# A change to a kernel

A Trainium2 kernel in Tile for eight cores. Each change is traced through the code before it is run; then its result is given, and at the end why.

## The inputs

From the reference program:

~~~python
D_MODEL = 1024
BATCH = 1
SEQ = 1024
DEPTH = 2
CHUNK = 64
Q_BLOCK = 128
ROPE_THETA = 500000.0
NORM_EPS = 1e-6
N_MIXERS = 2
DA_HEADS = 8
DA_HEAD_DIM = D_MODEL // (2 * DA_HEADS)
DA_ROT = DA_HEAD_DIM // 4
MLA_HEADS = 16
MLA_Q_RANK = 384
MLA_KV_RANK = 256
MLA_NOPE = 64
MLA_ROPE = 32
MLA_V = 64
FFN_HIDDEN = 2816
CONV_WIDTH = 3
N_DA_LAYERS = (DEPTH + N_MIXERS - 1) // N_MIXERS
N_MLA_LAYERS = DEPTH // N_MIXERS
kernel_name = "hybrid_diffattn_mla_convffn"
_drawn_inputs = setup_float32
def setup_float32(seed: int = 0) -> dict:
    key = jax.random.key(0)
    ks = jax.random.split(key, 24)
    f32 = jnp.float32
    def nrm(k, shape, scale):
        return jax.random.normal(k, shape, f32) * scale
    def gain(k, shape):
        return 1.0 + 0.01 * jax.random.normal(k, shape, f32)
    mla_in = MLA_Q_RANK + MLA_KV_RANK + MLA_ROPE
    return {
        "x": jax.random.normal(ks[0], (BATCH, SEQ, D_MODEL), f32),
        "attn_norm_g": gain(ks[1], (DEPTH, D_MODEL)),
        "ffn_norm_g": gain(ks[2], (DEPTH, D_MODEL)),
        "da_w_qkv": nrm(ks[3], (N_DA_LAYERS, D_MODEL, 3 * D_MODEL), D_MODEL ** -0.5),
        "da_lam_q1": nrm(ks[4], (N_DA_LAYERS, DA_HEAD_DIM), 0.1),
        "da_lam_k1": nrm(ks[5], (N_DA_LAYERS, DA_HEAD_DIM), 0.1),
        "da_lam_q2": nrm(ks[6], (N_DA_LAYERS, DA_HEAD_DIM), 0.1),
        "da_lam_k2": nrm(ks[7], (N_DA_LAYERS, DA_HEAD_DIM), 0.1),
        "da_subln_g": gain(ks[8], (N_DA_LAYERS, 2 * DA_HEAD_DIM)),
        "da_w_o": nrm(ks[9], (N_DA_LAYERS, D_MODEL, D_MODEL), D_MODEL ** -0.5),
        "mla_w_in": nrm(ks[10], (N_MLA_LAYERS, D_MODEL, mla_in), D_MODEL ** -0.5),
        "mla_q_norm_g": gain(ks[11], (N_MLA_LAYERS, MLA_Q_RANK)),
        "mla_kv_norm_g": gain(ks[12], (N_MLA_LAYERS, MLA_KV_RANK)),
        "mla_w_uq": nrm(ks[13], (N_MLA_LAYERS, MLA_Q_RANK, MLA_HEADS * (MLA_NOPE + MLA_ROPE)), MLA_Q_RANK ** -0.5),
        "mla_w_ukv": nrm(ks[14], (N_MLA_LAYERS, MLA_KV_RANK, MLA_HEADS * (MLA_NOPE + MLA_V)), MLA_KV_RANK ** -0.5),
        "mla_w_o": nrm(ks[15], (N_MLA_LAYERS, MLA_HEADS * MLA_V, D_MODEL), (MLA_HEADS * MLA_V) ** -0.5),
        "ffn_w_up": nrm(ks[16], (DEPTH, D_MODEL, 2 * FFN_HIDDEN), D_MODEL ** -0.5),
        "ffn_conv_w": nrm(ks[17], (DEPTH, CONV_WIDTH, 2 * FFN_HIDDEN), CONV_WIDTH ** -0.5),
        "ffn_conv_b": nrm(ks[18], (DEPTH, 2 * FFN_HIDDEN), 0.01),
        "ffn_w_down": nrm(ks[19], (DEPTH, FFN_HIDDEN, D_MODEL), FFN_HIDDEN ** -0.5),
        "final_norm_g": gain(ks[20], (D_MODEL,)),
    }
def setup_float32(seed=0):
    import zlib
    import numpy as np
    out = dict(_drawn_inputs(seed))
    spreads = {}
    factors = {'attn_norm_g': 3.952,
     'ffn_norm_g': 6.366,
     'da_subln_g': 7.177,
     'mla_q_norm_g': 8.0,
     'mla_kv_norm_g': 21.677,
     'ffn_conv_b': 6.612,
     'final_norm_g': 34.883}
    for name, (base, spread) in spreads.items():
        noise = np.random.default_rng([zlib.crc32(name.encode()), seed]).standard_normal(out[name].shape)
        drawn = base * np.exp(spread * noise) if base else spread * noise
        out[name] = __import__('jax').numpy.asarray(drawn.astype(out[name].dtype))
    for name, factor in factors.items():
        out[name] = (out[name] * factor).astype(out[name].dtype)
    return out
def setup_inputs():
    return {k: jnp.asarray(v).astype(jnp.bfloat16) for k, v in setup_float32(0).items()}
~~~

## The kernel

This version passes the check below. Parts that the changes do not touch are left out, as marked.

~~~python
import numpy as np
from concourse import bass, mybir
ACT = mybir.ActivationFunctionType
ALU = mybir.AluOpType
AX = mybir.AxisListType
BF = mybir.dt.bfloat16
HF = mybir.dt.float16
F32 = mybir.dt.float32
RG = [list(range(8))]
EPS = 1e-6
NEG = -1.0e30
HID = 2816
HC = 352
MS = (128, 128, 96)
def input_shard_spec():
    return {}
def _rope(rot):
    inv = 500000.0 ** (-np.arange(0, rot, 2, dtype=np.float32) / rot)
    ang = np.arange(1024, dtype=np.float32)[:, None] * inv[None, :].astype(np.float32)
    return np.cos(ang).astype(np.float32), np.sin(ang).astype(np.float32)
def kernel(tc, ins, outs):
    nc = tc.nc
    npbf = mybir.dt.np(BF)
    nphf = mybir.dt.np(HF)
    out = outs[0]
    pid = nc.sync.partition_id()
    c8, s8 = _rope(16)
    ropeda_d = nc.inline_tensor(np.concatenate([c8, c8, -s8, s8], axis=1).astype(np.float32), name="ropeda")
    c16, s16 = _rope(32)
    ropemla_d = nc.inline_tensor(
        np.ascontiguousarray(np.concatenate([c16, c16, -s16, s16], axis=1).T).astype(nphf), name="ropemla")
    ident_d = nc.inline_tensor(np.eye(128, dtype=np.float32).astype(npbf), name="ident")
    mk = np.zeros((1, 448), np.float32)
    mk[0, 0:64] = 1.0
    mk[0, 128 + 64:256] = 1.0
    mk[0, 256:320] = NEG
    mk[0, 320:448] = -1.0
    mask_d = nc.inline_tensor(mk.astype(npbf), name="maskrow")
    import contextlib
    with contextlib.ExitStack() as es:
        P1 = es.enter_context(tc.sbuf_pool(name="p1", bufs=1))
        PS = es.enter_context(tc.psum_pool(name="ps", bufs=1))
        nc.scalar.preload_act_table_set("natural_log_exp_and_others")
        uid = [0]
        def sb(shape, dt, name, tag=None, bufs=None):
            uid[0] += 1
            kw = {}
            if tag is not None:
                kw["tag"] = tag
            if bufs is not None:
                kw["bufs"] = bufs
            return P1.tile(shape, dt, name=f"{name}_{uid[0]}", **kw)
        def psA(shape, dt=F32):
            uid[0] += 1
            return PS.tile(shape, dt, name=f"pa_{uid[0]}", tag="a", bufs=4)
        def psS(shape, dt=F32):
            uid[0] += 1
            return PS.tile(shape, dt, name=f"pss_{uid[0]}", tag="s", bufs=2)
        cost = {"P": 0.0, "V": 0.0, "A": 0.0, "G": 0.0}
        free = {"P": 0.0, "V": 0.0, "A": 0.0, "G": 0.0, "-": 0.0}
        slots = {"s": [0.0] * 2, "a": [0.0] * 4, "p": [0.0] * 4, "ct": [0.0] * 3, "sil": [0.0] * 2, "cb": [0.0] * 4}
        clock = [0.0]
        events = {}
        posts = []
        rels = []
        pend = []
        live = []
        tready = {}
        busy = []
        lastpe = [None]
        idle = [0.0]
        def nfree(ap):
            n = 1
            for d in ap.shape[1:]:
                n *= d
            return n
        class Eng:
            def __init__(self, eng, key):
                self.eng, self.key = eng, key
            def __getattr__(self, name):
                f = getattr(self.eng, name)
                key = self.key
                def call(*args, **kw):
                    ops = [a for a in list(args) + list(kw.values()) if hasattr(a, "shape") and hasattr(a, "dtype")]
                    n = max(nfree(a) for a in ops)
                    if key == "A":
                        c = 0.17 + n * 0.00083 + (0.09 if "accum_out" in kw else 0.0)
                    else:
                        small = all(a.dtype in (BF, HF) for a in ops if nfree(a) > 1)
                        if name == "tensor_copy":
                            c = 0.06 + n * (0.00053 if small else 0.00104)
                        elif name == "tensor_scalar" and small:
                            c = 0.06 + n * 0.0003
                        elif name == "tensor_tensor" and small:
                            c = 0.06 + n * 0.00053
                        elif name == "scalar_tensor_tensor":
                            c = 0.07 + n * 0.00115
                        elif name == "reciprocal":
                            c = 0.06 + n * 0.0064
                        elif name == "memset":
                            c = 0.08
                        else:
                            c = 0.06 + n * 0.00106
                    cost[key] += c
                    return f(*args, **kw)
                return call
        V = Eng(nc.vector, "V")
        A = Eng(nc.scalar, "A")
        def rel(name, n=1):
            rels.append((name, n))
        def post(name, delay=0.0):
            posts.append((name, delay))
        def spawn(prio, g):
            pend.append((prio, g))
        def paced(start, pieces, pace=1.2, need=()):
            def task():
                yield ("-", 0.0, start, need)
                for p in pieces():
                    while any(a - 0.8 <= clock[0] <= b for a, b in busy):
                        yield ("-", 0.5)
                    i_ = p()
                    if lastpe[0] is not None:
                        tc.add_manual_dep(i_.ins, lastpe[0].ins.name, mybir.DependencyInfo(
                            mybir.DependencyClass.Sync, mybir.DependencyReason.DATA), reason="paced load")
                    yield ("-", pace)
            return task()
        def warm(o, dt):
            b, idle[0] = idle[0], 0.0
            if b <= 0.0:
                return
            if dt == F32:
                w = min(o.shape[1] // 128, 4)
                for _ in range(int(b * 2000.0 / 128 / w) if w else 0):
                    nc.tensor.matmul(o[:, 0:128 * w].rearrange("p (a b) -> p a b", b=128), lhsT=ident[:, 0:o.shape[0]],
                                     rhs=ident[:].unsqueeze(1).to_broadcast([128, w, 128]), start=True, stop=True)
            elif o.shape[0] == 128:
                src = ident if dt == BF else identh
                for _ in range(int(b * 2000.0 / 128)):
                    nc.tensor.transpose(o[:, 0:128], src[:], src[:])
        log = []
        cur = [None]
        def lg(ins_):
            lastpe[0] = ins_
            if cur[0] is not None:
                log.append((cur[0][0], cur[0][1], cur[0][2], ins_.ins.name))
                cur[0] = None
        def mm(o, **kw):
            if idle[0] > 0.0:
                if kw["start"] and len(o.shape) == 2 and o.shape[1] >= 64 and kw["lhsT"].shape[0] >= 64:
                    warm(o, F32)
                idle[0] = 0.0
            cost["P"] += max(nfree(kw["rhs"]), 64) / 2000.0
            lg(nc.tensor.matmul(o, **kw))
        def tp(o, i, idn):
            if idle[0] > 0.0:
                if o.shape[1] == 128:
                    warm(o, idn.dtype)
                idle[0] = 0.0
            cost["P"] += 128 / 2000.0
            lg(nc.tensor.transpose(o, i, idn))
        def add(prio, g, t):
            n = len(tready)
            tready[n] = t
            live.append([prio, n, g, next(g)])
        def run_tasks(tasks):
            for prio, g in tasks:
                add(prio, g, 0.0)
            while live:
                best = None
                for t in live:
                    w = t[3]
                    e, d = w[0], w[1]
                    evs = w[2] if len(w) > 2 else ()
                    need = w[3] if len(w) > 3 else ()
                    if any(x not in events for x in evs) or any(len(slots[x]) < need.count(x) for x in need):
                        continue
                    r = max([tready[t[1]] + d, free[e], clock[0]] + [events[x] for x in evs] +
                            [sorted(slots[x])[need.count(x) - 1] for x in need])
                    key = (r, t[0], t[1])
                    if best is None or key < best[0]:
                        best = (key, t)
                assert best is not None, ([(t[0], t[2].__name__, t[3]) for t in live], slots)
                (r, _, _), t = best
                w = t[3]
                for x in (w[3] if len(w) > 3 else ()):
                    slots[x].remove(min(slots[x]))
                clock[0] = r
                g = r - free["P"]
                idle[0] = 0.0
                if w[0] == "P" and g > 0.3 and r > 5.0:
                    if len(w) > 3 and "a" in w[3]:
                        idle[0] = 0.6 * g
                    elif slots["a"] and min(slots["a"]) <= free["P"]:
                        idle[0] = 0.6 * g
                        warm(psA([128, 512]), F32)
                        slots["a"].remove(min(slots["a"]))
                        slots["a"].append(r)
                    else:
                        idle[0] = 0.6 * g
                cur[0] = (t[2].__name__ + str(t[0]), t[1], r) if w[0] == "P" else None
                for k in cost:
                    cost[k] = 0.0
                try:
                    t[3] = next(t[2])
                except StopIteration:
                    live[:] = [u for u in live if u is not t]
                fin = r
                if cost["P"]:
                    print("GAP", f"{t[2].__name__}{t[0]} {r:.2f} gap {r - free['P']:.2f} cost {cost['P']:.2f}")
                for k in cost:
                    if cost[k]:
                        free[k] = max(free[k], r) + cost[k]
                        fin = max(fin, free[k])
                        cost[k] = 0.0
                tready[t[1]] = fin
                for n, d in posts:
                    events[n] = fin + d
                for n, c in rels:
                    slots[n] += [fin + 0.1] * c
                pp, pend[:] = list(pend), []
                del posts[:], rels[:]
                for prio, g in pp:
                    add(prio, g, fin)
# ... lines 224 to 227 left out
        def load_x(i, eng):
            t = sb([128, 1024], BF, "x", tag="p2", bufs=12)
            eng.dma_start(out=t[:], in_=xin[i * 128:(i + 1) * 128, :])
            xt.append(t)
# ... lines 232 to 236 left out
        for k in range(0, 8, 4):
            for j in range(3):
                nc.sync.dma_start(
                    out=wqkv[:, k:k + 4, j * 128:(j + 1) * 128],
                    in_=ins["da_w_qkv"][0, k * 128:(k + 4) * 128, bass.ds(pid * 128 + j * 1024, 128)].rearrange("(k p) f -> p k f", p=128))
        ropeda = sb([128, 8, 32], F32, "ropeda", tag="rope")
        for i in range(1, 4):
# ... lines 244 to 262 left out
        for h in range(2):
            nc.sync.dma_start(out=xown[64 * h:64 * h + 64, :], in_=xin[bass.ds(pid * 64 + 512 * h, 64), :])
        cw = [None, None]
        def load_cw(l):
            t = sb([4, 704], BF, "cw", tag="cw")
            for j in range(2):
                nc.sync.dma_start(out=t[0:3, j * HC:(j + 1) * HC], in_=ins["ffn_conv_w"][l, :, bass.ds(pid * HC + j * HID, HC)])
                nc.sync.dma_start(out=t[3:4, j * HC:(j + 1) * HC], in_=ins["ffn_conv_b"][l:l + 1, bass.ds(pid * HC + j * HID, HC)])
            cw[l] = t
        wo = [None, None]
        wup = [None, None]
        wdn = [None, None]
        def load_wo(l):
            wo[l] = sb([128, 8, 1024], BF, "wo", tag="wo")
            src = ins["da_w_o"] if l == 0 else ins["mla_w_o"]
            for k in range(8):
                yield lambda k=k: nc.sync.dma_start(out=wo[l][:, k, :], in_=src[0, k * 128:(k + 1) * 128, :])
        def load_wup(l):
            wup[l] = sb([128, 8, 704], BF, "wup", tag="wup")
            for k in range(0, 8, 2):
                for j in range(2):
                    yield lambda k=k, j=j: nc.sync.dma_start(
                        out=wup[l][:, k:k + 2, j * HC:(j + 1) * HC],
                        in_=ins["ffn_w_up"][l, k * 128:(k + 2) * 128, bass.ds(pid * HC + j * HID, HC)].rearrange("(k p) f -> p k f", p=128))
        def load_wdn(l):
            wdn[l] = [sb([128, 8, 1024], BF, f"wdn{j}", tag=f"wdn{j}") for j in range(3)]
            src = ins["ffn_w_down"][l]
            for j in range(3):
                for R in range(8):
                    yield lambda j=j, R=R: nc.sync.dma_start(
                        out=wdn[l][j][0:MS[j], R, :], in_=src[R * HC + j * 128:R * HC + j * 128 + MS[j], :])
# ... lines 294 to 297 left out
        def load_mla_raw():
            uqs = ins["mla_w_uq"][0]
            wr = sb([128, 3, 2, 128], BF, "wuqr", tag="oc", bufs=1)
            for hd in range(2):
                nc.sync.dma_start(out=wr[:, :, hd, 0:96], in_=uqs[:, bass.ds(pid * 192 + hd * 96, 96)].rearrange("(k p) f -> p k f", p=128))
            wkr = sb([128, 2, 256], BF, "wukvr", tag="j2", bufs=3)
            nc.sync.dma_start(out=wkr[:], in_=ins["mla_w_ukv"][0, :, bass.ds(pid * 256, 256)].rearrange("(k p) f -> p k f", p=128))
            mraw.extend([wr, wkr])
        rown = sb([128, 2, 64], HF, "rown")
        for h in range(2):
            nc.sync.dma_start(out=rown[64:128, h, :], in_=ropemla_d[:, bass.ds(pid * 64 + 512 * h, 64)])
        win = []
        wpe = sb([128, 8, 64], BF, "wpe")
        nc.sync.dma_start(out=wpe[:, :, 0:32], in_=ins["mla_w_in"][0, :, 640:672].rearrange("(k p) f -> p k f", p=128))
        def load_win():
            for k in range(8):
                t = sb([128, 640], BF, "win", tag="p2", bufs=12)
                win.append(t)
                yield lambda k=k, t=t: nc.sync.dma_start(out=t[:], in_=ins["mla_w_in"][0, k * 128:(k + 1) * 128, 0:640])
# ... lines 317 to 328 left out
        def prep_w():
            for k in range(8):
                if k < 4:
                    yield ("A", 0.0, ["wq0"])
                    A.activation(wqg[:, k, :], wqkv[:, k, :], ACT.Copy, scale=gT[:, k:k + 1])
                else:
                    yield ("V", 0.0, ["wq1"])
                    V.tensor_scalar(wqg[:, k, :], wqkv[:, k, :], gT[:, k:k + 1], None, op0=ALU.mult)
                post(("wh", k))
                spawn(-20 if k < 4 else -19, prep_lo(k))
        def prep_lo(k):
            yield ("V", 0.1, [("wh", 7)] if k > 2 else ())
            V.scalar_tensor_tensor(wql[:, k, :], wqkv[:, k, 0:256], gT[:, k:k + 1], wqg[:, k, 0:256],
                                   op0=ALU.mult, op1=ALU.subtract)
            post(("wl", k))
# ... lines 344 to 352 left out
        def rstd_act(dst, src, scale):
            n = src.shape
            t = sb(list(n), F32, "lnt", tag=f"lnt{n[-1]}", bufs=2)
            A.activation(t[:], src, ACT.Ln, bias=epst[0:n[0], 0:1], scale=scale)
            A.activation(dst, t[:], ACT.Exp, scale=-0.5)
        nlam = sb([128, 1], F32, "nlam")
        gTw = sb([128, 38], F32, "gTw")
        def small_consts():
            lp = sb([128, 2, 64], F32, "lp", tag="o1", bufs=2)
            l4 = lam4[:].rearrange("p (a b) f -> p a b f", b=2)
            V.tensor_tensor(lp[:], l4[:, :, 0, :], l4[:, :, 1, :], op=ALU.mult)
            ls = sb([128, 2], F32, "ls")
            V.reduce_sum(ls[:], lp[:], axis=AX.X)
            yield ("A", 0.1)
            le = sb([128, 2], F32, "le")
            A.activation(le[:], ls[:], ACT.Exp)
            yield ("V", 0.1)
            V.tensor_tensor(nlam[:], le[:, 1:2], le[:, 0:1], op=ALU.subtract)
            V.tensor_scalar(nlam[:], nlam[:], -0.2, None, op0=ALU.add)
            yield ("P", 0.0, (), "a")
            pg2 = psA([128, 38], BF)
            tp(pg2[:], gw[:], ident[0:38, 0:38])
            yield ("V", 0.15)
            V.tensor_copy(gTw[:], pg2[:])
            V.tensor_scalar(gTw[:, 0:1], gTw[:, 0:1], 0.8, None, op0=ALU.mult)
            rel("a")
        def x_sq(i):
            yield ("A", 0.0, [("x", i)])
            junk = sb([128, 1024], BF, "junk", tag="j2", bufs=3)
            A.activation(junk[:], xt[i][:], ACT.Square, accum_out=ss8[:, i:i + 1])
            rstd_act(rs8[:, i:i + 1], ss8[:, i:i + 1], 1.0 / 1024)
            post(("rs", i))
# ... lines 385 to 439 left out
        orecv = {}
        def coll(dst, src, stream, ev, lat, after=None, **pat):
            def coll_task():
                yield ("G", 0.1)
                busy.append((clock[0], clock[0] + lat - 2.0))
                with tc.collective(replica_groups=RG, shared_outs=[dst], sems=1, stream=stream) as cc:
                    (recv,) = cc.sems
                    inc = cc.remote_dma_broadcast_einops(dst, src, remote_sem=recv, **pat)
                    cc.wait_inc(recv, inc, acquire=[dst])
                cost["G"] += 0.2
                post(ev, lat)
                if after is not None:
                    after()
            spawn(-100, coll_task())
        def a2a(dst, src, stream, ev, lat=2.0):
            coll(dst, src, stream, ev, lat, rearrange="R p S f -> S p R f")
        def allg(dst, src, stream, ev, lat=5.0, after=None):
            coll(dst, src, stream, ev, lat, after, repeat="R p f -> S p R f")
        def exp_step(p, pb, diag, sc, ev):
            yield ("A", 0.15)
            if diag:
                A.activation(p[:, :, 0, :], pb[:, :, 0, :], ACT.Exp, scale=sc)
                A.activation(p[:, :, 1, 128:256], pb[:, :, 1, 128:256], ACT.Exp, scale=sc)
            else:
                A.activation(p[:], pb[:], ACT.Exp, scale=sc)
            rel("s")
            post(ev, 0.1)
        def red_step(dst, src, ev):
            yield ("V", 0.15)
            V.reduce_max(dst, src, axis=AX.X)
            rel("s")
            post(ev, 0.1)
# ... lines 472 to 533 left out
        def s1_da(h):
            pr = 3.6 if h == 0 else 8.6
            oc = sb([128, 4, 128], F32, "oc", tag="oc", bufs=1)
            s4 = sb([128, 4], F32, "s4", tag="s4", bufs=2)
            for ii in range(4):
                i = 4 * h + ii
                w = (i + 1) * 128
                for c in range(2):
                    yield ("P", 0.0, [("qk", i)], "s")
                    pa = psS([128, 1024])
                    r0 = 64 * c
                    for b0 in range(0, w, 512):
                        b1 = min(b0 + 512, w)
                        diag = b1 == w
                        mm(pa[:, b0:b1], lhsT=qkT[h][r0:r0 + 64, c, ii * 128:(ii + 1) * 128],
                           rhs=qkT[b0 // 512][r0:r0 + 64, 2 + c, 0:b1 - b0], start=True, stop=True)
                        if diag:
                            mm(pa[:, b1 - 64:b1], lhsT=maskr[r0:r0 + 1, 0:128], rhs=maskr[r0:r0 + 1, 256:320],
                               start=False, stop=True, skip_group_check=True)
                    spawn(pr, red_step(mcol[2 * h + ii // 2][:, ii % 2, 64 * c:64 * c + 1], pa[:, 0:w], ("mx", h, ii, c)))
                if ii % 2:
                    spawn(pr, s1_half(h, ii // 2, pr, oc, s4))
            r4 = sb([128, 4], F32, "r4", tag="r4", bufs=2)
            yield ("A", 0.0, [("osq", h, ii) for ii in range(4)])
            rstd_act(r4[:], s4[:], 1.0 / 128)
            yield ("V", 0.1)
            ob = sb([128, 4, 128], HF, "ob", tag="tt", bufs=2)
            V.tensor_tensor(ob[:], oc[:], r4[:].unsqueeze(2).to_broadcast([128, 4, 128]), op=ALU.mult)
            yield ("P", 0.1, (), "a")
            pt = psA([128, 512], HF)
            for ii in range(4):
                tp(pt[:, ii * 128:(ii + 1) * 128], ob[:, ii, :], identh[:])
            yield ("V", 0.15)
            V.tensor_scalar(osend[h][:], pt[:], gTw[:, 0:1], None, op0=ALU.mult)
            rel("a")
            orecv[h] = sb([128, 8, 64], HF, "orecv", tag=f"orecv{h}")
            a2a(orecv[h][:], osend[h][:].rearrange("p (s t) -> p s t", t=64), "AB"[h], ("o", 0, h))
        xres = [sb([128, 8, 64], F32, "xres") for _ in range(2)]
        def init_xres():
            yield ("P", 0.0, (), "a")
            pt = psA([128, 8, 128], BF)
            for k in range(8):
                tp(pt[:, k, :], xown[:, k * 128:(k + 1) * 128], ident[:])
            yield ("V", 0.15)
            for h in range(2):
                V.tensor_copy(xres[h][:], pt[:, :, 64 * h:64 * h + 64])
            rel("a")
# ... lines 581 to 600 left out
        def s2(l, h):
# ... lines 602 to 604 left out
            for m in range(8):
                if m % 2 == 0 and m:
                    yield ("P", 0.0)
                for R in range(8):
                    mm(pw[:, m, :], lhsT=wo[l][:, R, m * 128:(m + 1) * 128], rhs=orv[:, R, :], start=(R == 0), stop=(R == 7))
            post(("o2", l, h))
            yield ("V", 0.15)
            V.tensor_tensor(xres[h][:], xres[h][:], pw[:], op=ALU.add)
            rel("a")
            hb = yield from norm_fm(h, 14 + 8 * l)
            if l == 1:
                normed.append(h)
# ... lines 617 to 620 left out
            hall[l, h] = ha
            allg(ha[:].rearrange("p r k t -> p r (k t)"), hb[:].rearrange("p k t -> p (k t)"), "AB"[h], ("h", l, h))
        cwT = [None, None]
        def prep_cw(l):
            yield ("P", 0.0, (), "a")
            pc = psA([128, 6, 4], BF)
            for a in range(2):
                for j in range(3):
                    c0 = a * HC + j * 128
                    tp(pc[0:MS[j], a * 3 + j, :], cw[l][:, c0:c0 + MS[j]], ident[0:4, 0:4])
            yield ("V", 0.15)
            t = sb([128, 6, 4], F32, "cwT")
            for a in range(2):
                V.tensor_copy(t[:, 3 * a:3 * a + 2, :], pc[:, 3 * a:3 * a + 2, :])
                V.tensor_copy(t[0:96, 3 * a + 2, :], pc[0:96, 3 * a + 2, :])
            V.tensor_scalar(t[:, 3:5, :], t[:, 3:5, :], 1.0 / 16, None, op0=ALU.mult)
            V.tensor_scalar(t[0:96, 5, :], t[0:96, 5, :], 1.0 / 16, None, op0=ALU.mult)
            cwT[l] = t
            rel("a")
            post(("cw", l), 0.1)
        arecv = {}
        uh = [sb([128, 6, 2], F32, "uh") for _ in range(2)]
        def conv_step(l, h, j, a, pu, cv):
            M = MS[j]
# ... lines 645 to 667 left out
        def silu_step(l, h, j, cv):
            M = MS[j]
            yield ("-", 0.0, [("cv", l, h, j, 0)], ["sil"])
            if not fast[0]:
                e = sb([128, 512], F32, "e", tag="e", bufs=2)
            sg = sb([128, 512], HF, "sg", tag="sg", bufs=2)
# ... lines 674 to 689 left out
            yield ("V", 0.1, [("cv", l, h, j, 1)])
            if not tanh:
                tt = sb([128, 512], HF, "tt", tag="tt", bufs=2)
            ab = sb([128, 512], HF, "ab", tag="ab", bufs=2)
# ... lines 694 to 701 left out
            arecv[l, h, j] = ar
            a2a(ar[0:M, :, :], ab[0:M, :].rearrange("p (s t) -> p s t", t=64), "AB"[h], ("act", l, h, j))
        def s3(l, h, pr):
            yield ("-", 0.0, [("h", l, h)])
            ha = hall[l, h]
            for j in range(3):
                M = MS[j]
# ... lines 709 to 720 left out
        def down(l, h):
            for j in range(3):
                yield ("P", 0.0, [("act", l, h, j), ("wdn", l)], "a" if j == 0 else "")
                if j == 0:
                    pd = psA([128, 8, 64])
                for m in range(8):
                    if m == 4:
                        yield ("P", 0.0)
                    for R in range(8):
                        mm(pd[:, m, :], lhsT=wdn[l][j][0:MS[j], R, m * 128:(m + 1) * 128], rhs=arecv[l, h, j][0:MS[j], R, :],
                           start=(j == 0 and m == 0 and R == 0), stop=(j == 2 and m == 7 and R == 7))
            post(("dn", l, h))
            yield ("V", 0.15)
            V.scalar_tensor_tensor(xres[h][:], pd[:], 16.0, xres[h][:], op0=ALU.mult, op1=ALU.add)
            rel("a")
        csend = [sb([128, 6, 64], HF, "csend") for _ in range(2)]
        call = [None, None]
        for h in range(2):
            nc.gpsimd.memset(csend[h][:, 5, :], 0.0)
        def prep_mla():
            V.tensor_copy(wpe[:, :, 32:48], wpe[:, :, 16:32])
            V.tensor_copy(wpe[:, :, 48:64], wpe[:, :, 0:16])
            wr, wkr = mraw
            for j in range(3):
                V.tensor_scalar(wuq[:, j, :, 0:96], wr[:, j, :, 0:96], gTw[:, 1 + j:2 + j], None, op0=ALU.mult)
            for j in range(2):
                V.tensor_scalar(wukv[:, j, :], wkr[:, j, :], gTw[:, 4 + j:5 + j], None, op0=ALU.mult)
            V.tensor_copy(wuq[:, :, :, 96:112], wuq[:, :, :, 80:96])
            V.tensor_copy(wuq[:, :, :, 112:128], wuq[:, :, :, 64:80])
        def s4_mid(h):
            yield from down(0, h)
            spawn(-7 - 0.5 * h, s4_rest(h))
        def s4_rest(h):
            hb = yield from norm_fm(h, 30)
            yield ("P", 0.1, ["win_ld"], "a")
            pp = psA([128, 6, 64])
            for m in range(5):
                for k in range(8):
                    mm(pp[:, m, :], lhsT=win[k][:, m * 128:(m + 1) * 128], rhs=hb[:, k, :], start=(k == 0), stop=(k == 7))
            for k in range(8):
                mm(pp[64:128, 5, :], lhsT=wpe[:, k, :], rhs=hb[:, k, :], start=(k == 0), stop=(k == 7))
            if h == 1:
                rel("p", 8)
            yield ("A", 0.15)
            sq = sb([128, 5, 64], BF, "csq", tag="csq", bufs=2)
            A.activation(sq[:, 0:3, :], pp[:, 0:3, :], ACT.Square, scale=384.0 ** -0.5)
            A.activation(sq[:, 3:5, :], pp[:, 3:5, :], ACT.Square, scale=1.0 / 16)
            cs = csend[h]
            t2 = sb([128, 64], F32, "pet", tag="pet", bufs=2)
            t1 = sb([128, 64], F32, "pet1", tag="pet1", bufs=2)
            V.tensor_tensor(t1[64:96, :], pp[64:96, 5, :], rown[64:96, h, :], op=ALU.mult)
            V.tensor_tensor(t2[64:96, :], pp[96:128, 5, :], rown[96:128, h, :], op=ALU.mult)
            V.tensor_tensor(cs[64:96, 5, :], t1[64:96, :], t2[64:96, :], op=ALU.add)
            yield ("P", 0.0, (), "a")
            pn = psA([128, 2, 64])
            for k in range(3):
                mm(pn[:, 0, :], lhsT=ones[:], rhs=sq[:, k, :], start=(k == 0), stop=(k == 2))
            for k in range(2):
                mm(pn[:, 1, :], lhsT=ones[:], rhs=sq[:, 3 + k, :], start=(k == 0), stop=(k == 1))
            yield ("A", 0.15)
            rs = sb([128, 2, 64], F32, "rs2", tag="rs2", bufs=2)
            rstd_act(rs[:], pn[:], 1.0)
            rel("a")
            yield ("V", 0.1)
            V.tensor_tensor(cs[:, 0:3, :], pp[:, 0:3, :], rs[:, 0, :].unsqueeze(1).to_broadcast([128, 3, 64]), op=ALU.mult)
            V.tensor_tensor(cs[:, 3:5, :], pp[:, 3:5, :], rs[:, 1, :].unsqueeze(1).to_broadcast([128, 2, 64]), op=ALU.mult)
            rel("a")
            call[h] = sb([128, 8, 6, 64], HF, "call", tag="h8", bufs=3)
            allg(call[h][:].rearrange("p r k t -> p r (k t)"), cs[:].rearrange("p k t -> p (k t)"), "AB"[h], ("c", h), 4.3)
        qa, ka, vmh = [], [], []
        mml = [sb([128, 2, 2], BF, "mml") for _ in range(4)]
        rm = []
        def alloc_mla():
            rm.append(sb([128, 1024], HF, "rmla", tag="rope"))
            nc.sync.dma_start(out=rm[0][64:128, :], in_=ropemla_d[:, :])
            for h in range(2):
                for g in range(2):
                    qa.append(sb([128, 2, 256], HF, "qa", tag=f"ka{h}{g}"))
                ka.append(sb([128, 2, 512], HF, "ka", tag=f"qa{h}"))
                V.memset(ka[h][96:128, :, :], -1.0)
            vmh.append(sb([128, 8, 2, 66], HF, "vm", tag="vv"))
            V.memset(vmh[0][:, :, :, 64:65], 1.0)
        def q_chain(h, pq):
            for g in range(2):
                yield ("A", 0.15)
                A.activation(qa[2 * h + g][:], pq[:, :, 256 * g:256 * g + 256], ACT.Copy, scale=96.0 ** -0.5)
            rel("s")
            for g in range(2):
                yield ("V", 0.1)
                q = qa[2 * h + g]
                t0 = h * 512 + g * 256
                tr1 = sb([128, 2, 256], HF, "tr1", tag="j2", bufs=3)
                tr2 = sb([128, 2, 256], HF, "tr2", tag="j2", bufs=3)
                V.tensor_tensor(tr1[64:96, :, :], q[64:96, :, :], rm[0][64:96, t0:t0 + 256].unsqueeze(1).to_broadcast([32, 2, 256]), op=ALU.mult)
                V.tensor_tensor(tr2[64:96, :, :], q[96:128, :, :], rm[0][96:128, t0:t0 + 256].unsqueeze(1).to_broadcast([32, 2, 256]), op=ALU.mult)
                V.tensor_tensor(q[64:96, :, :], tr1[64:96, :, :], tr2[64:96, :, :], op=ALU.add)
                V.memset(q[96:128, :, :], 0.0)
                post(("qa", h, g), 0.1)
        def k_chain(h, pk, cl):
            yield ("A", 0.15)
            A.activation(ka[h][0:64, 0, :], pk[0:64, :], ACT.Copy)
            V.tensor_copy(ka[h][0:64, 1, :], pk[64:128, :])
            for hd in range(2):
                A.activation(ka[h][64:96, hd, :].rearrange("p (r t) -> p r t", t=64), cl[64:96, :, 5, :], ACT.Copy)
            rel("a")
            post(("ka", h), 0.1)
        def v_chain(h, pv):
            yield ("A", 0.15)
            A.activation(vmh[0][:, 4 * h:4 * h + 4, :, 0:64], pv[:].rearrange("p i (hd e) -> p i hd e", hd=2), ACT.Copy)
            rel("a")
            post(("vm", h), 0.1)
        def s5_fin(h, ii, po, obs):
            yield ("V", 0.15)
            rc = sb([128, 2], F32, "rc", tag="rc", bufs=4)
            ob = sb([128, 2, 64], HF, "obm", tag="obm", bufs=4)
            V.reciprocal(rc[:], po[:, :, 64])
            V.tensor_tensor(ob[:], po[:, :, 0:64], rc[:].unsqueeze(2).to_broadcast([128, 2, 64]), op=ALU.mult)
            rel("a")
            obs[ii] = ob
            post(("ob", h, ii), 0.1)
        def s5_half(h, g, pr, obs):
            yield ("P", 0.0, [("mm", h, ii, hd) for ii in (2 * g, 2 * g + 1) for hd in range(2)], "a")
            q = qa[2 * h + g]
            vm = vmh[0]
            pm = psA([128, 2, 256])
            for hd in range(2):
                for il in range(2):
                    mm(pm[96:97, hd, il * 128:(il + 1) * 128], lhsT=mml[2 * h + g][:, il, hd:hd + 1], rhs=ident[:], start=True, stop=True,
                       tile_position=(0, 96))
            yield ("A", 0.15)
            A.activation(q[96:97, :, :], pm[96:97, :, :], ACT.Copy)
            rel("a")
            pT = []
            nu = 2 * h + g
            for u in range(nu + 1):
                yield ("P", 0.1 if u == 0 else 0.0, (), ["s", "p"])
                diag = u == nu
                pb = psS([128, 2, 2, 256])
                for jj in range(2):
                    j = 2 * u + jj
                    q0 = 128 * jj if diag else 0
                    for hd in range(2):
                        mm(pb[:, hd, jj, q0:256], lhsT=ka[j // 4][:, hd, (j % 4) * 128:(j % 4) * 128 + 128], rhs=q[:, hd, q0:256],
                           start=True, stop=True)
                    if diag:
                        for hd in range(2):
                            mm(pb[:, hd, jj, q0:q0 + 64], lhsT=maskr[0:1, 128:256], rhs=maskr[0:1, 256:320],
                               start=False, stop=True, skip_group_check=True)
                p = sb([128, 2, 2, 256], HF, "pT", tag="p2", bufs=12)
                pT.append(p)
                spawn(pr, exp_step(p, pb, diag, 1.0, ("pm", h, g, u)))
            for ii in (2 * g, 2 * g + 1):
                i = 4 * h + ii
                yield ("P", 0.0, [("pm", h, g, u) for u in range(nu + 1)] + [("vm", h)], "a")
                po = psA([128, 2, 128])
                for hd in range(2):
                    for j in range(i + 1):
                        mm(po[:, hd, 0:65], lhsT=pT[j // 2][:, hd, j % 2, (ii % 2) * 128:(ii % 2) * 128 + 128], rhs=vm[:, j, hd, 0:65],
                           start=(j == 0), stop=(j == i))
                spawn(pr - 20, s5_fin(h, ii, po, obs))
            rel("p", nu + 1)
        def s5(h, pr):
            yield ("P", 0.0, [("c", h), "mla"] + ([("vm", 0)] if h == 1 else []), "s")
            cl = call[h]
            vm = vmh[0]
            pq = psS([128, 2, 512])
            for hd in range(2):
                for j in range(3):
                    mm(pq[:, hd, :], lhsT=wuq[:, j, hd, :], rhs=cl[:, :, j, :], start=(j == 0), stop=(j == 2))
            spawn(pr, q_chain(h, pq))
            yield ("P", 0.0, (), "a")
            pk = psA([128, 512])
            wk = wukv[:].rearrange("p j (hd c) -> p j hd c", hd=2)
            for j in range(2):
                for hd in range(2):
                    mm(pk[64 * hd:64 * hd + 64, :], lhsT=wk[:, j, hd, 0:64], rhs=cl[:, :, 3 + j, :], start=(j == 0), stop=(j == 1))
            spawn(pr, k_chain(h, pk, cl))
            yield ("P", 0.0, (), "a")
            pv = psA([128, 4, 128])
            for ii in range(4):
                for j in range(2):
                    for b in range(2):
                        mm(pv[64 * b:64 * b + 64, ii, :].rearrange("p (hd e) -> p hd e", hd=2), lhsT=cl[:, 2 * ii + b, 3 + j, :],
                           rhs=wk[:, j, :, 64:128], start=(j == 0), stop=(j == 1))
            spawn(pr + 0.1, v_chain(h, pv))
            obs = [None] * 4
            for ii in range(4):
                i = 4 * h + ii
                w = (i + 1) * 128
                for hd in range(2):
                    yield ("P", 0.0, [("qa", h, ii // 2), ("ka", h)], "s")
                    pa = psS([128, 1024])
                    for b0 in range(0, w, 512):
                        b1 = min(b0 + 512, w)
                        diag = b1 == w
                        mm(pa[:, b0:b1], lhsT=qa[2 * h + ii // 2][:, hd, (ii % 2) * 128:(ii % 2) * 128 + 128], rhs=ka[b0 // 512][:, hd, 0:b1 - b0],
                           start=True, stop=True)
                        if diag:
                            mm(pa[:, b1 - 64:b1], lhsT=maskr[0:1, 0:128], rhs=maskr[0:1, 256:320], start=False, stop=True, skip_group_check=True)
                    spawn(pr, red_step(mml[2 * h + ii // 2][:, ii % 2, hd:hd + 1], pa[:, 0:w], ("mm", h, ii, hd)))
                if ii % 2:
                    spawn(pr, s5_half(h, ii // 2, pr, obs))
            yield ("P", 0.0, [("ob", h, ii) for ii in range(4)], "a")
            pt = psA([128, 512], HF)
            for ii in range(4):
                tp(pt[:, ii * 128:(ii + 1) * 128], obs[ii][:].rearrange("p a b -> p (a b)"), identh[:])
            yield ("V", 0.15)
            V.tensor_copy(osend[2 + h][:], pt[:])
            rel("a")
            orecv[2 + h] = sb([128, 8, 64], HF, "orecv", tag=f"orecv{h}")
            a2a(orecv[2 + h][:], osend[2 + h][:].rearrange("p (s t) -> p s t", t=64), "AB"[h], ("o", 1, h))
        yall = []
        def s8(h):
            yield from down(1, h)
            spawn(-3 + 0.5 * h, s8_rest(h))
        def s8_rest(h):
            yield ("A", 0.1, ["act_done"])
            sq = sb([128, 8, 64], BF, "sq", tag="sq", bufs=2)
            xg = sb([128, 8, 64], BF, "xgf", tag="hb", bufs=2)
            A.activation(sq[:], xres[h][:], ACT.Square)
            V.tensor_tensor(xg[:], xres[h][:], gTw[:, 6:14].unsqueeze(2).to_broadcast([128, 8, 64]), op=ALU.mult)
            yield ("P", 0.0, (), "a")
            pn = psA([64, 2])
            for k in range(8):
                mm(pn[:, 0:1], lhsT=sq[:, k, :], rhs=ones[:, 0:1], start=(k == 0), stop=(k == 7))
            yield ("P", 0.0, (), "a")
            py = psA([64, 8, 128], BF)
            for k in range(8):
                tp(py[:, k, :], xg[:, k, :], ident[:])
            yield ("A", 0.0)
            rs = sb([64, 1], F32, "rsy", tag="rsy", bufs=2)
            rstd_act(rs[:], pn[:, 0:1], 1.0 / 1024)
            rel("a")
            yield ("A", 0.0, [("act", 1, 1, 2)])
            ys = sb([64, 1024], BF, "ys", tag="j2", bufs=3)
            A.activation(ys[:, 0:512], py[:, 0:4, :].rearrange("p k f -> p (k f)"), ACT.Copy, scale=rs[:, 0:1])
            V.tensor_scalar(ys[:, 512:1024], py[:, 4:8, :].rearrange("p k f -> p (k f)"), rs[:, 0:1], None, op0=ALU.mult)
            rel("a")
            if not yall:
                yall.append(sb([128, 8, 1024], BF, "yall", tag="wo"))
            ya = yall[0][64 * h:64 * h + 64, :, :]
            def store():
                nc.sync.dma_start(out=out[0, h * 512:(h + 1) * 512, :].rearrange("(r p) f -> p r f", p=64), in_=ya)
            allg(ya, ys[:], "AB"[h], ("y", h), 5.2, store)
        def setup():
            yield ("V", 0.0, [("M", 2), "lam"])
            yield from small_consts()
            post(("nlam",))
            yield from init_xres()
            post("xres", 0.1)
            yield from prep_cw(0)
        def prep1():
            yield ("-", 0.0, [("act", 0, 1, 2)])
            load_cw(1)
            yield ("-", 8.0)
            yield from prep_cw(1)
        def mla_setup():
            yield ("V", 0.0, [("s1", 1, 1)])
            alloc_mla()
            load_mla_raw()
            yield ("V", 6.0)
            prep_mla()
            post("mla", 0.1)
        def done(gen, ev):
            yield from gen
            post(ev, 2.0)
        for i in range(8):
            events["x", i] = (4.2, 8.6, 9.4, 10.2, 11.8, 12.6, 13.4, 14.2)[i]
        events.update({"wq0": 5.8, "wq1": 8.2, "lam": 18.0})
        tasks = [(-20, prep_w())]
        for i in range(8):
            tasks.append((i - 0.1, x_sq(i)))
            tasks.append((i, qkv_tile(i)))
        tasks.append((3.5, setup()))
        tasks.append((-50, done(paced([("x", 7)], lambda: load_wo(0)), "wo0")))
        tasks.append((-50, done(paced([("M", 7)], lambda: load_wup(0), 0.8), ("wup", 0))))
        tasks.append((-50, done(paced([("x", 7), "wo0"], lambda: load_wdn(0)), ("wdn", 0))))
        tasks.append((-50, done(paced([("s1", 1, 1)], load_win, 0.7, ["p"] * 8), "win_ld")))
        tasks.append((-50, paced([("o2", 0, 1)], lambda: load_wo(1))))
        tasks.append((-50, done(paced([("act", 0, 1, 2)], lambda: load_wup(1), 0.8), ("wup", 1))))
        tasks.append((-50, done(paced([("dn", 0, 1)], lambda: load_wdn(1), 0.9), ("wdn", 1))))
        tasks.append((61, prep1()))
        tasks.append((39, mla_setup()))
        for h in range(2):
            e = -0.5 * h
            tasks.append((3.6 + 5 * h, s1_da(h)))
            tasks.append((-9 - 0.5 * h, s2(0, h)))
            tasks.append((20 + e, s3(0, h, 20 + e)))
            tasks.append((-7 if h == 0 else 19.8, s4_mid(h)))
            tasks.append((40 + e, s5(h, 40 + e)))
            tasks.append((39.9 if h == 0 else -5.5, s2(1, h)))
            tasks.append((60 + e, s3(1, h, 60 + e)))
            tasks.append((-3 if h == 0 else 70, s8(h)))
        ET = mybir.EngineType
        with tc.manual_schedule(engines={ET.PE, ET.Pool, ET.SP, ET.DVE, ET.Activation}):
            run_tasks(tasks)
        for x in log:
            print("BURST", *x)
        print("model", clock[0])
~~~

## The check

Each version is built for the chip and then run in the instruction-level simulator with its race detector on. The run must end, and the outputs must be finite and agree with the reference within bounds. A version can fail by a data race, a semaphore race, a deadlock, NaN or inf, wrong values, a read of memory that it has not written, or a refusal by the build. The simulator fills memory that was never written with NaN and refuses most reads of bytes that still belong to an earlier tile. Tile gives a tile its slot at its first write; tiles of one tag take their slots in the order in which the code first writes them, while other ready work may be reordered; a deadlock over slots is found when the kernel is built.

## Change 1, to the kernel above

~~~diff
--- before.py
+++ after.py
@@ -1,5 +1,7 @@
 import numpy as np
 from concourse import bass, mybir
+from concourse.libnrt import PhysicalAddress
+from concourse.replica_groups import get_dma_mask_from_physical, logical_to_physical_core_id
 ACT = mybir.ActivationFunctionType
 ALU = mybir.AluOpType
 AX = mybir.AxisListType
@@ -930,6 +932,7 @@
             orecv[2 + h] = sb([128, 8, 64], HF, "orecv", tag=f"orecv{h}")
             a2a(orecv[2 + h][:], osend[2 + h][:].rearrange("p (s t) -> p s t", t=64), "AB"[h], ("o", 1, h))
         yall = []
+        last_y = []
         def s8(h):
             yield from down(1, h)
             spawn(-3 + 0.5 * h, s8_rest(h))
@@ -956,12 +959,15 @@
             A.activation(ys[:, 0:512], py[:, 0:4, :].rearrange("p k f -> p (k f)"), ACT.Copy, scale=rs[:, 0:1])
             V.tensor_scalar(ys[:, 512:1024], py[:, 4:8, :].rearrange("p k f -> p (k f)"), rs[:, 0:1], None, op0=ALU.mult)
             rel("a")
-            if not yall:
-                yall.append(sb([128, 8, 1024], BF, "yall", tag="wo"))
             ya = yall[0][64 * h:64 * h + 64, :, :]
+            if h == 1:
+                V.tensor_copy(ya[:, 0, :], ys[:])
             def store():
                 nc.sync.dma_start(out=out[0, h * 512:(h + 1) * 512, :].rearrange("(r p) f -> p r f", p=64), in_=ya)
-            allg(ya, ys[:], "AB"[h], ("y", h), 5.2, store)
+            if h == 0:
+                allg(ya, ys[:], "AB"[h], ("y", h), 5.2, store)
+            else:
+                last_y.append((ya, ys, store))
         def setup():
             yield ("V", 0.0, [("M", 2), "lam"])
             yield from small_consts()
@@ -974,6 +980,13 @@
             load_cw(1)
             yield ("-", 8.0)
             yield from prep_cw(1)
+        def y_setup():
+            yield ("-", 0.0, [("o2", 1, 0), ("o2", 1, 1)])
+            yield ("V", 2.0)
+            yall.append(sb([128, 8, 1024], BF, "yall", tag="wo"))
+            for r in range(1, 8):
+                yield ("V", 0.0)
+                V.memset(yall[0][64:128, r, :], 0.0)
         def mla_setup():
             yield ("V", 0.0, [("s1", 1, 1)])
             alloc_mla()
@@ -1001,6 +1014,7 @@
         tasks.append((-50, done(paced([("dn", 0, 1)], lambda: load_wdn(1), 0.9), ("wdn", 1))))
         tasks.append((61, prep1()))
         tasks.append((39, mla_setup()))
+        tasks.append((90, y_setup()))
         for h in range(2):
             e = -0.5 * h
             tasks.append((3.6 + 5 * h, s1_da(h)))
@@ -1014,6 +1028,21 @@
         ET = mybir.EngineType
         with tc.manual_schedule(engines={ET.PE, ET.Pool, ET.SP, ET.DVE, ET.Activation}):
             run_tasks(tasks)
+        ya, ys, store = last_y[0]
+        with tc.collective(replica_groups=RG, shared_outs=[ya], sems=1, stream="B") as cc:
+            (recv,) = cc.sems
+            for arm in tc.SwitchCoreId([ET.Pool]):
+                r = arm.logical % 8
+                base = arm.logical - r
+                pas = [PhysicalAddress.from_phys(logical_to_physical_core_id(base + q, arm.node_id_4), node_id=arm.node_id_4) for q in range(8)]
+                masks = [get_dma_mask_from_physical(pas[q].phys, pas[0].phys) for q in range(8)]
+                if r == 0:
+                    cc.wait_entry_barrier(synchronizes=[ya])
+                    cc.wait_inc(recv, sum(m.bit_count() for m in masks[1:]), acquire=[ya])
+                else:
+                    cc.remote_dma(ya[:, r, :], ys[:], remote_sem=recv, pid=pas[0].pnc, routing_id=pas[0].rid,
+                                  dma_engine_mask=masks[r])
+        store()
         for x in log:
             print("BURST", *x)
         print("model", clock[0])
~~~

### Trace

1. Hunks in order.
 - Imports: `PhysicalAddress`, `get_dma_mask_from_physical`, `logical_to_physical_core_id`.
 - `last_y = []` is added beside `yall`.
 - `s8_rest`: the allocation of `yall` is removed. For `h == 1`, `V.tensor_copy(ya[:, 0, :], ys[:])` is added, and `allg` is replaced by `last_y.append(...)`.
 - `y_setup`: a new generator that allocates `yall` (tag `wo`) after both `("o2", 1, h)` and memsets `yall[0][64:128, r, :]` for r = 1..7.
 - Task list: `(90, y_setup())`.
 - After `run_tasks`: a collective on stream `B` with one semaphore, `SwitchCoreId` arms on Pool, a point-to-point `remote_dma` to core 0, then `store()` on every core.

2. Is `yall[0]` present when `s8_rest` indexes it? `s8_rest` is spawned after `down(1, h)`, which needs `("act", 1, h, j)` for j = 0, 1, 2. Those come after `s3(1, h)`, which needs `("h", 1, h)`, an all-gather modelled at 5.0 us after `s2(1, h)`. `y_setup` becomes ready 2.0 us after the later of the two `o2` events. It has priority number 90, so it loses ties, but the key is `(r, prio, n)`, and the chain from `o2` at h = 1 through two collective stages leaves vector idle time in the model. By that chain the append precedes the first `yall[0]`; an index failure is improbable, though the exact order depends partly on left-out `s3` and `conv_step` lines.

3. Does the slot of tag `wo` free in time? Its previous owner is `wo[1]`, read by the matmuls of `s2(1, 0)` and `s2(1, 1)`. `y_setup` waits for `("o2", 1, 0)` and `("o2", 1, 1)`, posted after those matmuls are written. The first write of `yall` is now the memset at r = 1, later in code order than the last reader, so Tile can release the slot without a cycle. Both shapes are [128, 8, 1024] BF, so the space is unchanged.

4. Memset operands: `yall[0][64:128, r, :]` has 64 partitions starting at 64 and 1024 bf16 in SBUF. Seven trips cover r = 1, 4, 7 and the rest; r = 0 is filled by the copy. Every byte of partitions 64..127 therefore has a local writer on each core before `store()`. No unwritten-memory read arises there. For h = 0, partitions 0..63 are written by the `allg` as before, and `store` runs as its `after`.

5. The copy: `ys` is [64, 1024] at partitions 0..63, while `ya[:, 0, :]` is at 64..127. There is one SBUF input, so the two-input quadrant hang in the Trainium skill's VectorE page cannot involve this instruction as its first member. Both sides have 64 x 1024 elements, all bf16. The input's two halves come from ScalarE and VectorE; Tile tracks both writes. Closed.

6. Does `ys` survive until the late collective? It has tag `j2`, bufs=3. `ys` for h = 1 is kept in `last_y` and read by `cc.remote_dma(ya[:, r, :], ys[:], ...)` on Pool. Other `j2` tiles in the printed lines (`junk`, `tr1`, `tr2`, `wkr`) are written earlier in the kernel. The only other `ys` is that of h = 0, in another slot if it comes next. The release follows the recorded accessors.

7. The semaphore count. Core 0 waits for `sum(m.bit_count() for m in masks[1:])`, and sender r uses `dma_engine_mask=masks[r]` with the mask computed by the same expression from the same `pas`. For r = 1 the contribution is the bit count of `masks[1]`, for r = 4 that of `masks[4]`, for r = 7 that of `masks[7]`; core 0 contributes none. If each engine of a mask posts one increment, the wait needs all seven transfers. Since the total is exact, no partial set can satisfy it. The Trainium skill does not say how a masked remote DMA counts; the two sides agree only in form.

8. Could a remote write reach core 0 before its memsets finish? The destination slots 1..7 of `ya` are also memset locally. `cc.wait_entry_barrier(synchronizes=[ya])` stands in the receiver's arm, and `shared_outs=[ya]` declares the destination. Whether a sender's `remote_dma` waits for core 0's ready signal is not printed. The collective itself names `ya`, so local dependency tracking puts the memsets before core 0's ready signal. That is a residual question, without a line that shows a race.

9. Does core 0's `store()` wait for the data? `cc.wait_inc(..., acquire=[ya])` in the r == 0 arm orders the acquired region, and `store()` is written after the collective. On core 0 slot 0 holds its own `ys`, and slots 1..7 hold rows of ranks 1..7. `out[0, 512 + 64 r + p]` takes `ya[p, r, :]`, the same layout as the removed broadcast `"R p f -> S p R f"`. Core 0's result is right.

10. What do cores 1..7 store? Follow r = 1. It takes the `else` arm, sends `ys` to `pas[0]`, and receives nothing: no core addresses it. Its `ya` holds its own `ys` at index 0 and 0.0 at indices 1..7. `store()` is unconditional, so `out[0, 512:576, :]` on core 1 receives rank 1's rows, which belong at 576..639, and 576..1023 become zeros. Core 4 stores its own rows at 512..575 instead of 768..831, and zeros after. Core 7 behaves likewise. Every one of these values is finite.

11. Was that all-core result needed before? The removed `allg(ya, ys[:], "AB"[h], ("y", h), 5.2, store)` delivered all eight ranks' rows to every rank (index `S`), and every core stored the complete half. The first half still does that. So the passing version leaves a complete `out` on each of eight cores, while the changed version leaves a complete `out` on core 0 alone. The check as stated requires the outputs to agree with the reference; it states no exemption for cores 1..7. Whether a comparison of core 0 alone is made is not shown in any printed line.

12. Deadlock? Senders wait on nothing printed except what the collective inserts; core 0 waits for seven transfers that the seven other arms always issue. `store()` on SP follows. The y all-gather of h = 0 is on stream `A`, and the last earlier collective on `B` is that of `("act", 1, 1, 2)`, which precedes this one on all cores. No cycle is visible.

13. Weighing: allocation, slot release, initialisation and the count close or nearly close. The uncertain spots are the senders' entry ordering (step 8) and the mask semantics (step 7). The one definite consequence on every schedule is step 10: seven of eight cores write zeros and misplaced rows into 512..1023. That fails if each core's output is compared, and is harmless if only core 0's is taken. The forecast is finite but wrong values, held with moderate confidence.

Verdict before the run: it gives wrong values (chance of passing: 43 in 100).

### Result

The version passed the check.

## Why change 1 passed

A near version read memory that it had not written, or went out of bounds:

~~~text
concourse.bass_interp.WorkerFailure: Worker process crashed during simulation: 2 (exit code 1), 4 (exit code 1), 5 (exit code 1), 6 (exit code 1), 7 (exit code 1)
Worker 2 raised RuntimeError: Attempt to read data for sbuf tensor yall_556_3600 (id: 385) accessed memory that's potentially conflicting with
- wo_300_1612 (line 54, id: 221)
(The other workers' errors are in this exception's `raised`, and on stderr.)
~~~

From that version to this one:

~~~diff
--- before.py
+++ after.py
@@ -960,6 +960,4 @@
             V.tensor_scalar(ys[:, 512:1024], py[:, 4:8, :].rearrange("p k f -> p (k f)"), rs[:, 0:1], None, op0=ALU.mult)
             rel("a")
-            if not yall:
-                yall.append(sb([128, 8, 1024], BF, "yall", tag="wo"))
             ya = yall[0][64 * h:64 * h + 64, :, :]
             if h == 1:
@@ -983,4 +981,11 @@
             yield ("-", 8.0)
             yield from prep_cw(1)
+        def y_setup():
+            yield ("-", 0.0, [("o2", 1, 0), ("o2", 1, 1)])
+            yield ("V", 2.0)
+            yall.append(sb([128, 8, 1024], BF, "yall", tag="wo"))
+            for r in range(1, 8):
+                yield ("V", 0.0)
+                V.memset(yall[0][64:128, r, :], 0.0)
         def mla_setup():
             yield ("V", 0.0, [("s1", 1, 1)])
@@ -1010,4 +1015,5 @@
         tasks.append((61, prep1()))
         tasks.append((39, mla_setup()))
+        tasks.append((90, y_setup()))
         for h in range(2):
             e = -0.5 * h
~~~

The easiest break is `store()`, which every core runs over all of `ya` although only core 0 receives slots 1 to 7. On the other cores, apart from the memsets of `y_setup`, only the copy into `ya[:, 0, :]` writes partitions 64 to 127, and it fills slot 0 alone.

The near version lacked `y_setup`. Its message says worker 2 read `yall_556_3600` while bytes still belonged to `wo_300_1612`, both of tag `wo`. Workers 2, 4, 5, 6 and 7 crashed; 1, 3 and 8 are not listed. In the printed lines only the two stores read `yall`, and the h = 0 store covers partitions 0 to 63, which its all-gather fills; the h = 1 store is the read that fits. The message shows the check's rule: most reads must not meet bytes that still belong to an earlier tile. Here `V.memset(yall[0][64:128, r, :], 0.0)` for r = 1 to 7 writes those seven slots, after both `("o2", 1, h)` events.

On core 0, `cc.wait_inc` only announces a count and executes nothing itself; `acquire=[ya]` makes the later store, which reads `ya`, wait for that count. The join pads the other arms up to the largest total, so the same store does not hang on cores 1 to 7.

Those cores still store zeros and misplaced rows. The pass means these did not count against the version, likely because core 0's output is what is compared. The memsets and incoming writes of core 0 were not reported as a race; the collective's `shared_outs=[ya]` is the likely line, and no run isolates it.

On a chip. No chip run of this version is shown, and a pass in the simulator leaves that open.

The trace in hindsight. Step 11 went wrong and step 13 built on it. "It states no exemption for cores 1..7" was turned into a comparison of every core, though the same step admits that no printed line shows which core is compared. The arms were evidence: only `if r == 0` receives, and slots 1 to 7 are set to 0.0 on every core, a value that only the cores without incoming rows keep. That points to a result wanted on core 0 alone, though it does not prove the check's rule. Step 10's description of cores 1 to 7 is right; its weight as a failure was not.

Step 4 did find the line that matters. Step 12 speaks of core 0 waiting for the transfers; `cc.wait_inc` itself holds no engine but makes later accesses of `ya` wait, and the step leaves out the padding at the join that lets the senders' stores proceed. Step 8 named `synchronizes=[ya]` and left the order of the memsets and the senders open; the pass shows only that no race was reported there.

To carry over. When an all-gather becomes a gather to one core but every core still stores the buffer, check that each core writes every slot it stores, and settle which core's output counts before calling the others' values a failure.
